# A change to a kernel

A Trainium2 kernel in raw Bass. Each change is traced through the code before it is run; then its result is given, and at the end why.

## The inputs

From the reference program:

~~~python
D_MODEL = 1024
BATCH = 1
SEQ = 256
DEPTH = 2
N_META = 16
GRID_W = 64
BLOCK = 128
FRONT_PAD = BLOCK - N_META
EPS = 1e-6
D_FF = 4 * D_MODEL
A_HEADS = 4
A_DK = 128
A_DV = 128
A_CHUNK = 64
A_CONV = 5
A_QKW = A_HEADS * A_DK
A_VW = A_HEADS * A_DV
B_HEADS = 8
B_KV = 2
B_HD = 64
B_WIN = 128
B_QW = B_HEADS * B_HD
B_KVW = B_KV * B_HD
C_HEADS = 8
C_KV = 2
C_HD = 128
C_QW = C_HEADS * C_HD
C_KVW = C_KV * C_HD
ROPE_THETA = 10000.0
MIX_AB = A_VW + B_QW
AB_SIZES = (A_QKW, A_QKW, A_VW, A_VW, 2 * A_HEADS, 2 * A_HEADS, B_QW, B_KVW, B_KVW)
IN_AB = sum(AB_SIZES)
IN_C = C_QW + 2 * C_KVW
N_MEM = 256
NEG_INF = -1e30
HEAD_DIM = 64
ROPE_DIM = HEAD_DIM // 4
ROPE_THETA_2 = 500000.0
A_HEADS_2 = 8
A_WIDTH = A_HEADS_2 * HEAD_DIM
MOBA_BLOCK = 256
MOBA_TOPK = 3
MOBA_QCHUNK = 32
B_GROUPS = 8
B_WIDTH = B_GROUPS * HEAD_DIM
GMLP_CHUNK = 128
GLA_HEADS = 4
GLA_DK = (D_MODEL // 2) // GLA_HEADS
GLA_DV = D_MODEL // GLA_HEADS
GLA_LOWRANK = 16
GLA_TAU = 16.0
GLA_CHUNK = 64
def setup_inputs(seed=0):
    out = dict(first_inputs(seed))
    for name, value in second_inputs(seed + 1).items():
        if name != "x":
            out[name + "_2"] = value
    return out
def setup_inputs(seed=0):
    import zlib
    import numpy as np
    out = dict(_drawn_inputs(seed))
    spreads = {}
    factors = {'attn_norm_g': 3.498,
     'a_out_norm_g': 5.881,
     'b_q_norm_g': 8.0,
     'b_k_norm_g': 8.0,
     'b_sink': 8.0,
     'c_q_norm_g': 8.0,
     'c_k_norm_g': 8.0,
     'norm_mix_2': 3.08,
     'norm_mem_q_2': 8.0,
     'norm_mem_kv_2': 8.0,
     'norm_ffn_2': 3.991,
     'ev_q_gain_2': 8.0,
     'ev_k_gain_2': 8.0,
     'ev_b_s_2': 8.0,
     'ev_ln_g_2': 8.0,
     'ev_ln_b_2': 8.0,
     'od_b_g_2': 8.0,
     'od_o_gain_2': 7.978,
     'xa_q_gain_2': 8.0,
     'xa_k_gain_2': 8.0}
    for name, (base, spread) in spreads.items():
        noise = np.random.default_rng([zlib.crc32(name.encode()), seed]).standard_normal(out[name].shape)
        drawn = base * np.exp(spread * noise) if base else spread * noise
        out[name] = jnp.asarray(drawn.astype(out[name].dtype))
    for name, factor in factors.items():
        out[name] = (out[name] * factor).astype(out[name].dtype)
    return out
~~~

## The kernel

This version passes the check below. Parts that the changes do not touch are left out, as marked.

~~~python
from contextlib import ExitStack
import numpy as np
import concourse.bass as bass
from concourse import mybir
F32, F32R, I32 = mybir.dt.float32, mybir.dt.float32r, mybir.dt.int32
ALU, ACT, AX = mybir.AluOpType, mybir.ActivationFunctionType, mybir.AxisListType
P = 128
D = 1024
KD = D // P
NMETA, SEQ, GRID_W = 16, 256, 64
T = NMETA + SEQ
REAL = slice(NMETA, T)
TILES = [(0, NMETA), (NMETA, NMETA + P), (NMETA + P, T)]
WINDOW = 128
BLOCK = 512
# ... lines 16 to 37 left out
    for base in (0, 64):
# ... lines 39 to 62 left out
    early = {}
# ... lines 64 to 73 left out
        at, place = 0, {}
# ... lines 75 to 80 left out
    def __init__(self, first, blocks, up=None, down=None, token_blocks=(), done=None):
        self.first, self.blocks, self.n, self.up, self.down = first, blocks, len(blocks), up, down
        self.token_blocks, self.done = token_blocks, done
def weight_plan(w):
    phases, at = {}, 0
# ... lines 86 to 89 left out
        phases[name] = Phase(at, blocks, **more)
# ... lines 91 to 129 left out
    for layer in range(2):
# ... lines 131 to 133 left out
LATE_ROWS = {"conv": 0, "a_out": 60, "b_q": 61, "b_k": 62, "c_q": 63, "c_k": 64, "ev_q": 65, "ev_k": 66,
             "xa_q": 67, "xa_k": 71, "od_o": 75, "od_b": 83}
# ... lines 136 to 140 left out
def program(nc, w, out):
    phases, n_blocks = weight_plan(w)
    (_, C), (_, E) = shape_constants()
    (cw, ew) = (sum(n for _, n in C.values()), sum(n for _, n in E.values()))
    with ExitStack() as ctx:
# ... lines 146 to 154 left out
        a_hi, a_lo = sb("a_hi", [P, KD, T], F32R), sb("a_lo", [P, KD, T], F32R)
        cst = sb("cst", [P, cw])
        early = sb("early", [P, KD * SEQ])
# ... lines 158 to 167 left out
        psum = [ctx.enter_context(nc.psum_tensor(f"ps{i}", [P, 512], F32)) for i in range(8)]
        tile_bank, b4, b5, b6, b7 = psum[:4], psum[4], psum[5], psum[6], psum[7]
# ... lines 170 to 192 left out
        hn_sq, hn_r, hn_n, hn_t = area(work, 0, 2, 512), area(work, 1024, 2, T), area(work, 1568, 2, T), area(work, 2112, 2, T)
# ... lines 194 to 196 left out
        gain_rows, late_rows = area(mx, 3 * D, P), area(mx, 3 * D + P, P)
# ... lines 198 to 216 left out
        a_log, dt_bias, sink = area(small, 256, 8), area(small, 264, 8), area(small, 272, 8)
# ... lines 218 to 229 left out
        wg1, wg2 = area(small, 300, KD, 16), area(mx, 13312, BLOCK)
# ... lines 231 to 234 left out
        x_in, ident_in, cst_in, gains_in, rows_in, misc_in, late_in, mem_in, ws_in, wg_in = (
            sem(n) for n in "x_in ident_in cst_in gains_in rows_in misc_in late_in mem_in ws_in wg_in".split())
# ... lines 237 to 240 left out
        operand_high, operand_split = sem("operand_high"), sem("operand_split")
# ... lines 242 to 245 left out
        hn_squared, hn_summed, hn_ln, hn_rs, hn_scaled = (
            sem(n) for n in "hn_squared hn_summed hn_ln hn_rs hn_scaled".split())
        hn_swapped, hn_roped, hn_gated = sem("hn_swapped"), sem("hn_roped"), sem("hn_gated")
        at_scored, at_biased, at_max, at_exp, at_prob = (
            sem(n) for n in "at_scored at_biased at_max at_exp at_prob".split())
        at_turned, at_copied, at_summed = sem("at_turned"), sem("at_copied"), sem("at_summed")
# ... lines 252 to 276 left out
        def quarter(part, b, q):
            return part[:, q].rearrange("p (k n) -> p k n", n=(2 if wide[b] else 1) * P)
        def attention_out(operand, x):
            return operand[x["parts"], x["chunks"], x["tokens"]]
        def attention_bank(x, v):
            n = x["chunks"].stop - x["chunks"].start
            return tile_bank[v % 3][x["parts"], 0:n * P].rearrange("p (c q) -> p c q", q=P)[:, :, 0:x["nq"]]
        def g_out(c):
            return gt[:, c].rearrange("p (g i) -> p g i", g=4)
        def ev_fill(i):
            return 4 + 3 * i // 2, 4 + 3 * (i + 1) // 2
        def window_units():
# ... lines 289 to 293 left out
        DELTA_BANKS = ((b4, b5, b6, b7), tuple(tile_bank))
# ... lines 295 to 318 left out
        def first_of(name):
            return phases[name].first
        block = ctx.enter_context(nc.Block())
        @block.sync
        def _(sp):
            sp.dma_start(x_rows, w["x"][0].rearrange("(m p) d -> p m d", p=P)).then_inc(x_in, 16)
            for i, name in enumerate(("attn_norm_g", "mlp_norm_g", "norm_mix_2", "norm_mem_q_2", "norm_mem_kv_2", "norm_ffn_2")):
                sp.dma_start(gain_rows[16 * i:16 * i + 16], w[name].rearrange("l (k p) -> (l k) p", p=P))\
# ... lines 327 to 332 stand in the diff
                for into, width, source in loads:
                    chunks = source.shape[1]
                    slot = raw[:, b % 2]
                    if wide[b]:
                        target = slot.rearrange("p (k two) n -> p k (two n)", two=2)[:, 0:chunks]
                    else:
                        target = slot[:, 0:chunks, into:into + width]
                    sp.dma_start(target, source).then_inc(raw_in[b % 2], 16)
            for name, ph in phases.items():
# ... lines 342 to 349 left out
                        load(ph.first + i, ph.blocks[i])
                else:
                    for i, loads in enumerate(ph.blocks):
# ... lines 353 to 358 stand in the diff
            def split_ready(b, q, g=None):
                pe.wait_ge(low_split, looped(4 * b + q + 1, 4 * LOOP_BLOCKS, g))
            def transposed_tile(q, x, ts, bank, ready=None):
# ... lines 362 to 368 stand in the diff
                return mm
            def token_tile(q, n_quarters, n, x, ts, bank, at):
                for k in range(KD):
                    for i, (ux, wx) in enumerate(((0, w_hi), (0, w_lo), (1, w_hi))):
                        mm = pe.matmul(bank[:, at:at + n_quarters * n].rearrange("p (q n) -> p q n", n=n), x[ux][:, k, ts],
                                       wx[:, q:q + n_quarters, k * P:k * P + n],
                                       start=k == 0 and i == 0, stop=k == KD - 1 and i == 2)
# ... lines 376 to 379 left out
            def block_t(b, x, ts, ready=None, norm=None, then=None, g=None):
                for t in range(4):
                    if t == 2 and norm is not None:
                        norm_sum(norm)
                        if then is not None:
                            then()
                    tile_t(b, t, x, ts, ready if t == 0 else None, g)
            def tile_t(b, t, x, ts, ready=None, g=None):
                split_ready(b, t, g)
                bank_free(b, t, g)
                transposed_tile(t, x, ts, tile_bank[t], ready).then_inc(tile_summed, 1)
            def block_wide(b, unit, chunks, ts, ready, g=None):
                n = ts.stop - ts.start
                for t in range(8):
# ... lines 394 to 398 left out
                    for k in range(chunks):
                        if t == 0:
                            pe.wait_ge(operand_split, looped(ready + k + 1, 4 * LOOP_UNITS, g))
# ... lines 402 to 410 left out
            def tile_v(b, t, x, offset):
# ... lines 412 to 415 left out
                token_tile(t // 2 * 2, 2, P, x, slice(at_, at_ + P), tile_bank[t], 0).then_inc(tile_summed, 1)
# ... lines 417 to 434 left out
            ropes = [0]
            def hn_sum(u_, tiles, n, matrix):
                pe.wait_ge(hn_squared, u_ + 1)
# ... lines 438 to 443 left out
            def hn_swap(u_, r, n, swap):
                pe.wait_ge(hn_scaled, u_ + 1)
# ... lines 446 to 449 left out
            def head_norms(units, swap=None, between=None):
                base, r0 = hn[0], ropes[0]
                for i, (tiles, n, matrix) in enumerate(units):
                    hn_sum(base + i, tiles, n, matrix)
                    if swap is not None and i >= 1:
                        hn_swap(base + i - 1, r0 + i - 1, units[i - 1][1], swap)
                    if between is not None:
                        between(i)
                if swap is not None:
                    hn_swap(base + len(units) - 1, r0 + len(units) - 1, units[-1][1], swap)
                    ropes[0] += len(units)
                hn[0] += len(units)
            at = [0]
            def attention(units, following):
                base, split0, n = at[0], op[0], len(units)
# ... lines 465 to 472 left out
                def turn(i):
# ... lines 474 to 477 left out
                    for c, (rows, first, _) in enumerate(x["keys"]):
                        mm = pe.transpose((b6, b7)[v % 2][0:rows, c * P:c * P + x["nq"]],
                                          at_p[0:x["nq"], v % 3, first:first + rows], ident[0:x["nq"], 0:x["nq"]])
                    mm.then_inc(at_turned, 1)
                def values(i):
                    x, v = units[i], base + i
                    pe.wait_ge(at_copied, v + 1)
                    if i >= 3:
                        pe.wait_ge(operand_split, split0 + i - 2)
                    nv = len(x["keys"][0][2])
                    for r in range(nv):
                        for c, (rows, _, vs) in enumerate(x["keys"]):
                            mm = pe.matmul(tile_bank[v % 3][x["parts"], r * P:r * P + x["nq"]], vs[r],
                                           at_pt[0:rows, v % 2, c, 0:x["nq"]], start=c == 0,
                                           stop=c == len(x["keys"]) - 1)
                    mm.then_inc(at_summed, 1)
                pe.wait_ge(tile_read, tile_at[first_of(following)])
                for k in range(n + 5):
# ... lines 496 to 498 left out
                        turn(k - 3)
                    if k >= 5:
# ... lines 501 to 512 stand in the diff
                    block_t(first + 1, u, ts, g=g)
                    block_wide(first + 2, 0, 4, ts, base, g)
                    block_t(first + 3, u, ts, g=g)
                    block_wide(first + 4, 1, 4, ts, base + 4, g)
                last = first + phases[name].n - 3
                block_t(last, u, ts)
                for i in (N_UNITS - 2, N_UNITS - 1):
# ... lines 520 to 526 stand in the diff
                    b += 1
                    if i % 2 == 0 and i >= 2:
                        block_wide(b, i // 2 - 1, 4, ts, base + 2 * i - 4)
# ... lines 530 to 538 stand in the diff
                    if i >= 2:
                        pe.wait_ge(M["d_copied"], i - 1)
                    if i == 0:
                        pe.wait_ge(hn_scaled, hn[0])
                    for h in range(A_HEADS):
                        mm = pe.transpose((b4, b5)[i % 2][0:e - s, h * P:(h + 1) * P],
                                          qkv[:, source + h, s:e], ident)
# ... lines 546 to 555 left out
                for c, (s, e) in enumerate(TILES):
# ... lines 557 to 559 left out
                    for d in range(2):
                        rows, kk, kq, _ = DELTA_BANKS[d]
# ... lines 562 to 653 left out
            def linear_attention(memory_tiles):
# ... lines 655 to 683 left out
                for c in range(4):
                    half, cs = slice(64 * (c % 2), 64 * (c % 2) + 64), slice(64 * c, 64 * c + 64)
# ... lines 686 to 689 left out
                    for h in range(4):
                        for r in range(2):
                            vs = slice((2 * h + r) * P, (2 * h + r + 1) * P)
# ... lines 693 to 722 left out
            for k in range(KD):
                ks = slice(k * P, (k + 1) * P)
                turn_rows(tile_bank, [(0, NMETA, meta_rows[0:NMETA, ks])]
                          + [(NMETA + m * P, P, x_rows[:, m, ks]) for m in range(2)])
            pe.wait_ge(turn_read, n_turn[0])
            def turn_late_rows():
                pe.wait_ge(rows_in, 16 * N_ROW_LOADS)
# ... lines 730 to 736 stand in the diff
            b = first_of("ab_kvb")
            for t in range(3):
                split_ready(b, t if t < 2 else 3)
                bank_free(b, t)
                transposed_tile(t, u, full, tile_bank[t]).then_inc(tile_summed, 1 if t < 2 else 2)
            pe.wait_ge(tile_read, tile_at[b + 1])
            for m, (s, e) in enumerate(TILES):
# ... lines 744 to 747 left out
            pe.wait_ge(hn_scaled, hn[0])
# ... lines 749 to 751 left out
            for m, h in window_units():
                lo, hi = TILES[m]
                half = slice(64 * (h % 2), 64 * (h % 2) + 64)
                g = h // 4
                units.append(dict(
# ... lines 757 to 770 stand in the diff
                    norm_turn(rs, [0, 16, 144])
            pe.wait_ge(mem_in, 16)
            for k in range(KD):
                turn_rows((b4, b5), [(m * P, P, mem_rows[:, m, k * P:k * P + P]) for m in range(2)])
            b = first_of("c_kv")
            for t in range(2):
                split_ready(b, t)
                bank_free(b, t)
                transposed_tile(t, u, slice(0, T), tile_bank[t]).then_inc(tile_summed, 1)
# ... lines 780 to 785 left out
            token_tile(2, 2, P, u, slice(0, P), tile_bank[3], 0).then_inc(tile_summed, 1)
# ... lines 787 to 791 left out
            pe.wait_ge(hn_roped, ropes[0])
            pe.wait_ge(tile_read, tile_at[b + 1])
            units = []
            for m in range(2):
                for h in range(8):
                    g = h // 4
                    units.append(dict(
# ... lines 799 to 808 stand in the diff
                    block_t(b, u, REAL, ready=ready, norm=REAL)
                    norm_turn(rs, [16, 144])
                    block_t(b + 1, u, REAL)
                    block_v(b + 2, u, NMETA)
                    block_t(b + 3, u, REAL)
# ... lines 814 to 823 left out
                pe.wait_ge(operand_split, op[0])
# ... lines 825 to 831 left out
                if layer == 0:
                    memory_tiles(0, 4)
                    head_norms([(1, SEQ, blk64)] * 8, table("swap_halves"), between=lambda i: memory_tiles(*ev_fill(i)))
                    pe.wait_ge(hn_roped, ropes[0])
                    units = []
                    for m in range(2):
                        for h in range(8):
                            half = slice(64 * (h % 2), 64 * (h % 2) + 64)
                            units.append(dict(
                                q=[mq[half, h // 2, m * P:m * P + P]], k=[mk[half, h // 2, 0:(m + 1) * P]], nq=P,
# ... lines 842 to 856 stand in the diff
                units = []
                for m in range(2):
                    for h in range(4):
                        units.append(dict(
                            q=[xq[:, 2 * h + c, m * P:m * P + P] for c in range(2)],
                            k=[xk[:, 2 * h + c] for c in range(2)], nq=P, nk=SEQ, parts=slice(0, P),
# ... lines 863 to 869 stand in the diff
        def _(act):
            op, fin, step = [0], [0], [0]
            def link(ins):
                step[0] += 1
                ins.then_inc(act_step, 1)
                act.wait_ge(act_step, step[0])
            def split_high(b, q, g=None):
# ... lines 877 to 882 left out
                act.activation(quarter(w_hi, b, q), raw_quarter(b, q), ACT.Copy).then_inc(high_split, 1)
# ... lines 884 to 891 left out
            def finish_chunk(k, norm, ready, ts, source=None):
# ... lines 893 to 895 left out
                act.wait_ge(*ready)
                act.activation(u_hi[:, k, ts], x, ACT.Copy, scale=gain(norm, k)).then_inc(operand_high, 1)
# ... lines 898 to 902 left out
            def norm_rs(target, n, scale=1.0 / D):
                norms[0] += 1
                act.wait_ge(norm_summed, norms[0])
                act.activation(target, b7[:, 0:n], ACT.Ln, bias=eps, scale=scale).then_inc(norm_ln, 1)
# ... lines 907 to 913 stand in the diff
                    v = base + i
                    act.wait_ge(*wait)
                    if v >= 2:
                        act.wait_ge(hn_summed, v - 1)
                    act.activation(hn_sq[:, v % 2, 0:columns], source, ACT.Square).then_inc(hn_squared, 1)
                def scale(i):
# ... lines 920 to 926 stand in the diff
                    act.wait_ge(hn_ln, v + 1)
                    act.activation(hn_r[:, v % 2, 0:tokens], hn_r[:, v % 2, 0:tokens], ACT.Exp, scale=-0.5)\
                        .then_inc(hn_rs, 1)
                square(0)
                for i in range(n):
                    if i + 1 < n:
                        square(i + 1)
                    scale(i)
                    if between is not None:
                        between(i)
                hn[0] += n
            at = [0]
            def attention(units):
                base, n = at[0], len(units)
# ... lines 941 to 953 left out
                def copy(i):
# ... lines 955 to 958 left out
                    rows = x["rows"]
                    c = 0
                    while c < len(rows):
# ... lines 962 to 964 left out
                        ins = act.activation(at_pt[0:rows[c], v % 2, c:e, 0:x["nq"]],
# ... lines 966 to 968 left out
                    ins.then_inc(at_copied, 1)
                def result(i):
                    x, v = units[i], base + i
                    act.wait_ge(at_summed, v + 1)
                    act.activation(attention_out(a_hi, x), attention_bank(x, v), ACT.Copy).then_inc(operand_high, 1)
# ... lines 974 to 987 left out
            def mlp_relu(name, norm, ts):
                first, base, f0 = phases[name].first, op[0], ff[0]
                def up(b, unit, g=None):
                    for t in range(4):
                        act.wait_ge(ff_ready, looped(f0 + 4 * unit + t + 1, 4 * LOOP_UNITS, g))
                        act.activation(a_hi[:, 4 * (unit % 2) + t, ts], ff_a[:, t % 2, ts], ACT.Copy).then_inc(operand_high, 1)
# ... lines 994 to 1061 left out
            act.wait_ge(hn_scaled, hn[0])
            for g in range(2):
                for half in range(2):
                    ins = act.activation(kdup[64 * half:64 * half + 64, g], kb[64 * g:64 * g + 64], ACT.Copy)
            ins.then_inc(M["kv_dup"], 1)
            act.wait_ge(misc_in, 16 * N_MISC_LOADS)
            attention([dict(nq=TILES[m][1] - TILES[m][0], nk=T, kind="window", head=h, rows=[16, P, P],
                            parts=slice(64 * (h % 2), 64 * (h % 2) + 64), chunks=slice(4 + h // 2, 5 + h // 2),
# ... lines 1070 to 1078 left out
            for i, (m, source) in enumerate(delta_turns()):
                n = TILES[m][1] - TILES[m][0]
                act.wait_ge(M["d_turned"], i + 1)
                act.activation((v_tok if source == 8 else k_tok)[0:n, m], (b4, b5)[i % 2][0:n, 0:4 * P].rearrange(
                    "p (h d) -> p h d", h=4), ACT.Copy).then_inc(M["d_copied"], 1)
# ... lines 1084 to 1086 left out
            for c, (s, e) in enumerate(TILES):
# ... lines 1088 to 1094 left out
                for level in range(1, n_levels(n)):
                    for d in range(2):
                        act.wait_ge(M["d_w"], step_at(c, level, d) + 1)
                        act.activation(wt[d][0:n, 0:4 * n], DELTA_BANKS[d][3][0:n, 0:4 * n], ACT.Copy)\
                            .then_inc(M["d_w_copied"], 1)
            act.wait_ge(tile_read, tile_at[phases["ab_qkvz"].first] + 16)
# ... lines 1101 to 1113 stand in the diff
            norm_rs(rs, T)
            mlp_relu("mlp0", "attn1", slice(0, T))
            norm_rs(rs, T)
            stream("c_q", nothing)
            for k in range(KD):
# ... lines 1119 to 1125 left out
            b = tile_at[phases["c_q"].first]
# ... lines 1127 to 1133 left out
            for layer in range(2):
                def memory_operand():
                    for k in range(KD):
                        act.activation(a_hi[:, k, 0:SEQ], memory[:, k], ACT.Copy, scale=gain(f"memkv{layer}", k))\
                            .then_inc(operand_high, 1)
# ... lines 1139 to 1143 left out
                if layer == 0:
# ... lines 1145 to 1161 left out
                    head_norms([(x[:, i], SEQ, 1.0 / 64, SEQ, (tile_read, first + 4 * j + i + 1))
                                for j, x in enumerate((mq, mk)) for i in range(4)],
                               between=lambda i: memory_tiles(*ev_fill(i)))
                    attention([dict(nq=P, nk=(m + 1) * P, kind="causal", rows=[P] * (m + 1),
                                    parts=slice(64 * (h % 2), 64 * (h % 2) + 64), chunks=slice(h // 2, h // 2 + 1),
# ... lines 1167 to 1172 left out
                    act.activation(g_var, g_var, ACT.Exp, scale=-0.5).then_inc(M["g_ln"], 1)
                    for c in range(2):
                        act.wait_ge(M["g_read"], c + 1)
                        act.activation(a_hi[:, 4:8, 16 + c * P:16 + (c + 1) * P], g_out(c), ACT.Copy)\
                            .then_inc(operand_high, 1)
# ... lines 1178 to 1227 left out
        def _(dve):
# ... lines 1229 to 1247 left out
            def low_part(target, source, high):
                op[0] += 1
                dve.wait_ge(operand_high, op[0])
                dve.tensor_tensor(target, source, high.bitcast(F32), ALU.subtract).then_inc(operand_split, 1)
            def finish_low(k, norm, ts, source=None):
                op[0] += 1
                dve.wait_ge(operand_high, op[0])
                dve.scalar_tensor_tensor(u_lo[:, k, ts], hidden[:, k, ts], gain(norm, k),
                                         u_hi[:, k, ts].bitcast(F32), ALU.mult, ALU.subtract).then_inc(operand_split, 1)
# ... lines 1257 to 1260 left out
            def turn_rs(target, n):
                turns[0] += 1
                dve.wait_ge(rs_turned, turns[0])
                dve.tensor_copy(target, b6[:, 0:n * P].rearrange("p (m c) -> p m c", c=P)[:, :, 0]).then_inc(rs_tok_ready, 1)
# ... lines 1265 to 1270 left out
            def scaled_tokens(target, t, gt, column):
                dve.wait_ge(tile_summed, gt + 1)
                dve.tensor_scalar(target, tile_bank[t][:, 0:HALF], column, None, ALU.mult).then_inc(tile_read, 1)
# ... lines 1274 to 1278 left out
            hn, ropes, gated = [0], [0], [0]
            def head_norms(units, rope=None, gate=None, ts=slice(0, T), between=None):
                base, r0, n = hn[0], ropes[0], len(units)
                chunk = [0]
                def scale(i):
                    sources, gains_, targets = units[i]
                    v = base + i
                    dve.wait_ge(hn_rs, v + 1)
                    if rope is not None and r0 + i >= 2:
                        dve.wait_ge(hn_swapped, r0 + i - 1)
                    for source, g, target in zip(sources, gains_, targets):
                        w_ = source.shape[1]
                        if rope is not None:
                            target = hn_n[:, (r0 + i) % 2, 0:w_]
                        ins = dve.scalar_tensor_tensor(target, source, g, hn_r[:, v % 2, 0:w_], ALU.mult, ALU.mult)
                    ins.then_inc(hn_scaled, 1)
                def rotate(i):
                    r, target = r0 + i, units[i][2][0]
                    w_ = target.shape[1]
                    cos, sin = rope[i]
                    dve.wait_ge(hn_scaled, base + i + 1)
                    dve.tensor_tensor(target, hn_n[:, r % 2, 0:w_], cos, ALU.mult)
# ... lines 1301 to 1333 stand in the diff
                base, n = at[0], len(units)
                def maximum(i):
                    x, v = units[i], base + i
                    q, s, nk = slice(0, x["nq"]), v % 2, x["nk"]
                    dve.wait_ge(at_scored, v + 1)
                    logits = (b4, b5)[s][q, 0:nk]
                    if x["kind"]:
                        if v >= 2:
                            dve.wait_ge(at_exp, v - 1)
                        if x["kind"] == "window":
                            ins = dve.scalar_tensor_tensor(at_s[q, s, 0:nk], x["bias"][q], x["slope"], logits,
                                                           ALU.mult, ALU.add)
                        else:
                            ins = dve.tensor_tensor(at_s[q, s, 0:nk], logits, x["bias"], ALU.add)
# ... lines 1348 to 1384 left out
            def mlp_relu(name, norm, ts):
                first, base, f0 = phases[name].first, op[0], ff[0]
                def low(unit, t, g):
                    k = 4 * (unit % 2) + t
                    dve.wait_ge(operand_high, looped(base + 4 * unit + t + 1, 4 * LOOP_UNITS, g))
                    dve.tensor_tensor(a_lo[:, k, ts], ff_a[:, t % 2, ts], a_hi[:, k, ts].bitcast(F32), ALU.subtract)\
                        .then_inc(operand_split, 1)
# ... lines 1392 to 1465 left out
            dve.tensor_scalar(col("b_q"), col("b_q"), 64.0 ** -0.5, None, ALU.mult)
            dve.tensor_scalar(col("c_q"), col("c_q"), 128.0 ** -0.5, None, ALU.mult)
            dve.tensor_scalar(col("ev_q"), col("ev_q"), 64.0 ** -0.5, None, ALU.mult)
            dve.tensor_scalar(late[:, LATE_ROWS["xa_q"]:LATE_ROWS["xa_q"] + 4],
                              late[:, LATE_ROWS["xa_q"]:LATE_ROWS["xa_q"] + 4], 256.0 ** -0.5, None,
                              ALU.mult).then_inc(turn_read, 1)
# ... lines 1472 to 1480 left out
                dve.wait_ge(tile_read, tile_at[phases["ab_qkvz"].first] + c + 1)
                link(dve.tensor_scalar(qkv[:, c], xa[:, c, 0:T], col("conv", c), None, ALU.mult))
                for j in range(1, 5):
                    ins = dve.scalar_tensor_tensor(qkv[:, c], xa[:, c, j:j + T], col("conv", 12 * j + c), qkv[:, c],
                                                   ALU.mult, ALU.add)
# ... lines 1486 to 1666 left out
            for layer in range(2):
# ... lines 1668 to 1748 left out
                else:
# ... lines 1750 to 1768 left out
                        dve.tensor_scalar(la[:, h], (b5, b6)[h % 2][:, 0:SEQ], col("od_b", h), None, ALU.add)\
# ... lines 1770 to 1779 left out
                    ins.then_inc(M["l_scan"], 1)
# ... lines 1781 to 1797 left out
                    for c in range(4):
# ... lines 1799 to 1801 left out
                        if c < 3:
                            dve.wait_ge(M["l_ds"], c + 1)
                            for half in range(2):
                                new = (b4, b5)[half][:].rearrange("p (h v) -> p h v", h=2)
                                part = l_state[:, 2 * half:2 * half + 2]
                                if c == 0:
                                    ins = dve.tensor_copy(part, new)
                                else:
# ... lines 1810 to 1813 left out
                                    ins = dve.tensor_tensor(part, part, new, ALU.add)
                            ins.then_inc(M["l_dsr"], 1)
# ... lines 1816 to 1818 left out
                    head_norms([([lo_t[:, 2 * h + r] for r in range(2)], [col("od_o", 2 * h + r) for r in range(2)],
                                 [lo_t[:, 2 * h + r] for r in range(2)]) for h in range(4)],
                               gate=[lr[:, c] for c in range(8)], ts=REAL)
# ... lines 1822 to 1830 left out
                for x, g, between in ((xk, "xa_k", second_xq), (xq, "xa_q", None)):
                    head_norms([([x[:, 2 * h + r] for r in range(2)], [col(g, 2 * layer + r) for r in range(2)],
                                 [x[:, 2 * h + r] for r in range(2)]) for h in range(4)], between=between)
                attention([dict(nq=P, nk=SEQ, kind=None, parts=slice(0, P), chunks=slice(2 * h, 2 * h + 2),
                                tokens=slice(16 + m * P, 16 + (m + 1) * P)) for m in range(2) for h in range(4)])
                residual(f"x_out{layer}", f"ffn{layer}", REAL)
                rms_ready()
                mlp_swiglu(f"swiglu{layer}", "mix1" if layer == 0 else None, REAL)
            closing(2 + 2 * KD)
# ... lines 1840 to 1865 stand in the diff
                    pool.wait_ge(norm_summed, n)
                for k in range(KD):
                    f = fin[0]
# ... lines 1869 to 1871 left out
                        pool.tensor_copy(square_sum[:, ts], squares[:, f % 2, ts]).then_inc(sum_added, 1)
                    else:
                        pool.wait_ge(sum_added, f)
# ... lines 1875 to 1880 stand in the diff
                    mask = early_table(f"level{level}")[0:n, 0:n].unsqueeze(1).to_broadcast([n, 4, n])
                    for d in range(2):
                        if level == 0:
# ... lines 1884 to 1896 left out
            def later(target, source):
                pool.dma_start(target, source).then_inc(late_in, 16)
# ... lines 1899 to 1905 left out
            pool.wait_ge(turn_read, 2 + 2 * KD)
# ... lines 1907 to 1913 left out
            pool.wait_ge(turn_read, 2 + 2 * KD + 4)
# ... lines 1915 to 1926 left out
    (tables, _), (early, _) = shape_constants()
# ... lines 1928 to 1934 left out
~~~

## The check

Each version is built for the chip and then run in the instruction-level simulator with its race detector on. The run must end, and the outputs must be finite and agree with the reference within bounds. A version can fail by a data race, a semaphore race, a deadlock, NaN or inf, wrong values, a read of memory that it has not written, or a refusal by the build. The simulator fills memory that was never written with NaN and refuses most reads of bytes that still belong to an earlier tile. The race detector takes semaphore waits and drains, with what follows from them, as order. Queue order serves between TensorE's matmuls and transposes, except in the row-tile case below; on another engine it does not order a compute instruction's write after an earlier compute instruction's read, whatever the distance. It also counts as data races, when nothing orders them, two engines on one PSUM bank and 32-partition quadrant, reads included; two matmuls from different row tiles of one tiling mode into one bank and quadrant; and two Pool instructions in which different Q7 cores both read or both write the same 16 partitions, the cores being counted from each operand's start partition. A wait on an engine's compute instruction covers its earlier compute instructions. Most reads of SBUF or PSUM bytes last written under another tensor's name are refused, padding included.

## Change 1, to the kernel above

~~~diff
--- before.py
+++ after.py
@@ -327,6 +327,20 @@
                     .then_inc(gains_in, 16)
             sp.dma_start(meta_rows[0:NMETA], w["meta_tokens"]).then_inc(x_in, 16)
             sp.dma_start(ident, w["shape_tables"][:, 0:P]).then_inc(ident_in, 16)
+            def rows(target, at, n, source):
+                sp.dma_start(target[at:at + n], source).then_inc(rows_in, 16)
+            def late_parameters():
+                R = LATE_ROWS
+                rows(late_rows, R["conv"], 60, w["conv_w_a"].rearrange("o j (t p) -> (o j t) p", p=P))
+                for name, key in (("a_out", "a_out_norm_g"), ("c_q", "c_q_norm_g"), ("c_k", "c_k_norm_g")):
+                    rows(late_rows, R[name], 1, w[key])
+                for name, key in (("b_q", "b_q_norm_g"), ("b_k", "b_k_norm_g"), ("ev_q", "ev_q_gain_2"), ("ev_k", "ev_k_gain_2")):
+                    for half in range(2):
+                        rows(late_rows[:, 64 * half:64 * half + 64], R[name], 1, w[key])
+                for name, key in (("xa_q", "xa_q_gain_2"), ("xa_k", "xa_k_gain_2")):
+                    rows(late_rows, R[name], 4, w[key].rearrange("l (r p) -> (l r) p", p=P))
+                rows(late_rows, R["od_o"], 8, w["od_o_gain_2"].rearrange("o h (r p) -> (o h r) p", p=P))
+                rows(late_rows, R["od_b"], 4, w["od_b_g_2"].rearrange("o (r p) -> (o r) p", p=P))
             def load(b, loads, g=None):
                 if b >= 2:
                     sp.wait_ge(low_split, looped(4 * (b - 1), 4 * LOOP_BLOCKS, g))
@@ -353,6 +367,7 @@
                         load(ph.first + i, loads)
                         if ph.first + i == 0:
                             sp.dma_start(cst[:, P:cw], w["shape_tables"][:, P:cw]).then_inc(cst_in, 16)
+                            late_parameters()
         @block.tensor
         def _(pe):
             op = [0]
@@ -362,7 +377,7 @@
                 n = ts.stop - ts.start
                 for k in range(KD):
                     if ready is not None:
-                        pe.wait_ge(operand_split, ready + k + 1)
+                        pe.wait_ge(operand_split, ready[k])
                     for i, (wx, ux) in enumerate(((w_hi, 0), (w_hi, 1), (w_lo, 0))):
                         mm = pe.matmul(bank[:, 0:n], wx[:, q, k * P:(k + 1) * P], x[ux][:, k, ts],
                                        start=k == 0 and i == 0, stop=k == KD - 1 and i == 2)
@@ -501,12 +516,11 @@
                         values(k - 5)
                 at[0] += n
                 op[0] += n
-            def out_product(name, ts):
-                pe.wait_ge(operand_split, op[0])
+            def out_product(name, ts, ready):
                 for i in range(phases[name].n):
-                    block_t(phases[name].first + i, a, ts)
+                    block_t(phases[name].first + i, a, ts, ready=ready if i == 0 else None)
             def mlp_relu(name, ts):
-                first, ready = phases[name].first, hidden_ready()
+                first, ready = phases[name].first, chunks_ready()
                 base = op[0]
                 block_t(first, u, ts, ready=ready, norm=ts)
                 with pe.Fori(0, (N_UNITS - 2) // LOOP_UNITS) as g:
@@ -520,7 +534,7 @@
                     block_wide(last + i - N_UNITS + 3, i, 4, ts, base + 4 * i)
                 op[0] += D_FF // P
             def mlp_swiglu(name, ts):
-                b, ready = phases[name].first, hidden_ready()
+                b, ready = phases[name].first, chunks_ready()
                 base = op[0]
                 for i in range(D_FF2 // HALF):
                     block_t(b, u, ts, ready=ready if i == 0 else None, norm=ts if i == 0 else None)
@@ -530,9 +544,9 @@
                         b += 1
                 block_wide(b, D_FF2 // UNIT, D_FF2 % UNIT // P, ts, base + D_FF2 // UNIT * 4)
                 op[0] += D_FF2 // P
-            def hidden_ready():
-                op[0] += KD
-                return op[0] - KD
+            def chunks_ready(n=KD):
+                op[0] += n
+                return [op[0] - n + k + 1 for k in range(n)]
             def gated_delta():
                 for i, (m, source) in enumerate(delta_turns()):
                     s, e = TILES[m]
@@ -730,7 +744,7 @@
                 turn_rows((b4,), [(0, N_LATE_ROWS, late_rows[0:N_LATE_ROWS])])
             full = slice(0, T)
             pe.wait_ge(cst_in, 16)
-            block_t(first_of("ab_qkvz"), u, full, ready=hidden_ready(), norm=full, then=turn_late_rows)
+            block_t(first_of("ab_qkvz"), u, full, ready=chunks_ready(), norm=full, then=turn_late_rows)
             for i in range(1, 4):
                 block_t(first_of("ab_qkvz") + i, u, slice(0, T))
             block_t(first_of("ab_qb"), u, slice(0, T))
@@ -757,14 +771,14 @@
                     q=[qb[half, h // 2, lo:hi]], k=[kdup[half, g]], nq=hi - lo, nk=T, parts=half,
                     keys=[(e - s, s, [vb[0:e - s, c, 64 * g:64 * g + 64]]) for c, (s, e) in enumerate(TILES)]))
             attention(units, "ab_out")
+            window_ready = op[0]
             pe.wait_ge(M["silu_done"], 12)
             head_norms([(1, T, ones)] * 8)
             gated_delta()
             head_norms([(1, T, ones)] * 4)
-            op[0] += 4
-            out_product("ab_out", slice(0, T))
+            out_product("ab_out", full, chunks_ready(4) + [window_ready] * 4)
             mlp_relu("mlp0", full)
-            ready = hidden_ready()
+            ready = chunks_ready()
             for i in range(2):
                 block_t(first_of("c_q") + i, u, REAL, ready=ready if i == 0 else None, norm=full if i == 0 else None)
                 if i == 0:
@@ -799,10 +813,10 @@
                         q=[qc[:, h, m * P:m * P + P]], k=[kc[:, g]], nq=P, nk=T, parts=slice(0, P),
                         keys=[(e - s, s, [vc[0:e - s, c, g * P:g * P + P]]) for c, (s, e) in enumerate(TILES)]))
             attention(units, "c_out")
-            out_product("c_out", REAL)
+            out_product("c_out", REAL, [op[0] - 7 + h for h in range(8)])
             mlp_relu("mlp1", REAL)
             for layer in range(2):
-                ready = hidden_ready()
+                ready = chunks_ready()
                 name = ("ev_in", "od_in")[layer]
                 b = first_of(name)
                 if layer == 0:
@@ -842,15 +856,17 @@
                                 nk=(m + 1) * P, parts=half,
                                 keys=[(P, c * P, [mv[:, c, 64 * h:64 * h + 64]]) for c in range(m + 1)]))
                     attention(units, "mix_out0")
+                    ready = [op[0] - 6 + 2 * k for k in range(4)]
                     spatial_gating()
                     op[0] += 2
+                    ready += [op[0]] * 4
                 else:
                     linear_attention(memory_tiles)
                     head_norms([(2, SEQ, ones)] * 4)
-                    op[0] += 8
-                out_product(f"mix_out{layer}", REAL)
+                    ready = chunks_ready()
+                out_product(f"mix_out{layer}", REAL, ready)
                 b = first_of(f"xq{layer}")
-                block_t(b, u, REAL, ready=hidden_ready(), norm=REAL)
+                block_t(b, u, REAL, ready=chunks_ready(), norm=REAL)
                 head_norms([(2, SEQ, ones)] * 4, between=lambda t: tile_t(b + 1, t, u, REAL))
                 head_norms([(2, SEQ, ones)] * 4)
                 pe.wait_ge(hn_scaled, hn[0])
@@ -863,7 +879,7 @@
                             keys=[(P, c * P, [xv[:, c, (2 * h + r) * P:(2 * h + r + 1) * P] for r in range(2)])
                                   for c in range(2)]))
                 attention(units, f"x_out{layer}")
-                out_product(f"x_out{layer}", REAL)
+                out_product(f"x_out{layer}", REAL, [op[0] - 3 + k // 2 for k in range(KD)])
                 mlp_swiglu(f"swiglu{layer}", REAL)
             closing()
         @block.scalar
@@ -907,7 +923,7 @@
                 act.wait_ge(norm_ln, norms[0])
                 act.activation(target, target, ACT.Exp, scale=-0.5).then_inc(rs_ready, 1)
             hn = [0]
-            def head_norms(units, between=None):
+            def head_norms(units, between=None, used=lambda v, i: (hn_scaled, v - 1)):
                 base, n = hn[0], len(units)
                 def square(i):
                     source, columns, _, tokens, wait = units[i]
@@ -920,7 +936,9 @@
                     _, _, mean, tokens, _ = units[i]
                     v = base + i
                     act.wait_ge(hn_summed, v + 1)
-                    if v >= 2:
+                    if i >= 2:
+                        act.wait_ge(*used(v, i))
+                    elif v >= 2:
                         act.wait_ge(hn_scaled, v - 1)
                     act.activation(hn_r[:, v % 2, 0:tokens], (b4, b5)[v % 2][:, 0:tokens], ACT.Ln, bias=eps,
                                    scale=mean).then_inc(hn_ln, 1)
@@ -1101,13 +1119,17 @@
             act.activation(za, za, ACT.Silu).then_inc(M["silu_r"], 1)
             log_and_exp()
             def gated_norms(units, chunk_of):
-                head_norms(units)
-                for c in chunk_of:
-                    gated[0] += 1
-                    act.wait_ge(hn_gated, gated[0])
-                    act.activation(a_hi[:, c, gts], hn_t[:, (gated[0] - 1) % 2, 0:gts.stop - gts.start], ACT.Copy)\
-                        .then_inc(operand_high, 1)
-                    op[0] += 1
+                chunks, g0, per = list(chunk_of), gated[0], len(chunk_of) // len(units)
+                def high(i):
+                    for c in chunks[i * per:(i + 1) * per]:
+                        gated[0] += 1
+                        act.wait_ge(hn_gated, gated[0])
+                        act.activation(a_hi[:, c, gts], hn_t[:, (gated[0] - 1) % 2, 0:gts.stop - gts.start], ACT.Copy)\
+                            .then_inc(operand_high, 1)
+                        op[0] += 1
+                head_norms(units, between=lambda i: high(i - 1) if i else None,
+                           used=lambda v, i: (hn_gated, g0 + (i - 1) * per))
+                high(len(units) - 1)
             gated, gts = [0], slice(0, T)
             gated_norms([(o_delta[:, h], T, 1.0 / P, T, (M["d_o_read"], 6)) for h in range(4)], range(4))
             residual("ab_out", "mlp0", slice(0, T))
@@ -1301,33 +1323,45 @@
                     dve.wait_ge(hn_swapped, r + 1)
                     link(dve.tensor_tensor(hn_t[:, r % 2, 0:w_], (b6, b7)[r % 2][:, 0:w_], sin, ALU.mult))
                     dve.tensor_tensor(target, target, hn_t[:, r % 2, 0:w_], ALU.add).then_inc(hn_roped, 1)
+                def gate_source(i):
+                    dve.wait_ge(hn_squared, base + i + 1)
+                    sources, gains_, targets = units[i]
+                    for k, (source, g, target) in enumerate(zip(sources, gains_, targets)):
+                        ins = dve.scalar_tensor_tensor(target, source, g, gate[i * len(sources) + k], ALU.mult, ALU.mult)
+                    ins.then_inc(hn_scaled, 1)
                 def gates(i):
                     dve.wait_ge(hn_scaled, base + i + 1)
+                    dve.wait_ge(hn_rs, base + i + 1)
                     for target in units[i][2]:
                         c = gated[0]
                         if chunk[0] >= 2:
                             dve.wait_ge(operand_split, op[0])
                         w_ = target.shape[1]
-                        dve.tensor_tensor(hn_t[:, c % 2, 0:w_], target, gate[chunk[0]], ALU.mult).then_inc(hn_gated, 1)
+                        dve.tensor_tensor(hn_t[:, c % 2, 0:w_], target, hn_r[:, (base + i) % 2, 0:w_], ALU.mult)\
+                            .then_inc(hn_gated, 1)
                         gated[0] += 1
                         chunk[0] += 1
                         if chunk[0] >= 2:
                             low(chunk[0] - 2, c - 1)
                 def low(k, c):
                     low_part(a_lo[:, k, ts], hn_t[:, c % 2, 0:ts.stop - ts.start], a_hi[:, k, ts])
-                for i in range(n):
-                    scale(i)
-                    if rope is not None and i >= 1:
-                        rotate(i - 1)
-                    if between is not None:
-                        between(i)
-                if rope is not None:
-                    rotate(n - 1)
-                    ropes[0] += n
                 if gate is not None:
+                    gate_source(0)
                     for i in range(n):
+                        if i + 1 < n:
+                            gate_source(i + 1)
                         gates(i)
                     low(chunk[0] - 1, gated[0] - 1)
+                else:
+                    for i in range(n):
+                        scale(i)
+                        if rope is not None and i >= 1:
+                            rotate(i - 1)
+                        if between is not None:
+                            between(i)
+                    if rope is not None:
+                        rotate(n - 1)
+                        ropes[0] += n
                 hn[0] += n
             at = [0]
             def attention(units):
@@ -1840,26 +1874,6 @@
         @block.gpsimd
         def _(pool):
             fin = [0]
-            def rows(target, at, n, source):
-                pool.dma_start(target[at:at + n], source).then_inc(rows_in, 16)
-            R = LATE_ROWS
-            rows(late_rows, R["conv"], 60, w["conv_w_a"].rearrange("o j (t p) -> (o j t) p", p=P))
-            for name, key in (("a_out", "a_out_norm_g"), ("c_q", "c_q_norm_g"), ("c_k", "c_k_norm_g")):
-                rows(late_rows, R[name], 1, w[key])
-            for name, key in (("b_q", "b_q_norm_g"), ("b_k", "b_k_norm_g"), ("ev_q", "ev_q_gain_2"), ("ev_k", "ev_k_gain_2")):
-                for half in range(2):
-                    rows(late_rows[:, 64 * half:64 * half + 64], R[name], 1, w[key])
-            for name, key in (("xa_q", "xa_q_gain_2"), ("xa_k", "xa_k_gain_2")):
-                rows(late_rows, R[name], 4, w[key].rearrange("l (r p) -> (l r) p", p=P))
-            rows(late_rows, R["od_o"], 8, w["od_o_gain_2"].rearrange("o h (r p) -> (o h r) p", p=P))
-            rows(late_rows, R["od_b"], 4, w["od_b_g_2"].rearrange("o (r p) -> (o r) p", p=P))
-            def misc(target, source):
-                pool.dma_start(target, source).then_inc(misc_in, 16)
-            misc(early[:, 0:ew], w["early_tables"])
-            misc(a_log, w["a_log"].rearrange("o d h -> (o d h)").partition_broadcast(P))
-            misc(dt_bias, w["dt_bias"].rearrange("o d h -> (o d h)").partition_broadcast(P))
-            misc(sink, w["b_sink"].rearrange("o h -> (o h)").partition_broadcast(P))
-            misc(wg1, w["od_w_g1_2"][0].rearrange("(k p) r -> p k r", p=P))
             def add_squares(ts=slice(0, T)):
                 n = fin[0] // KD
                 if n >= 1:
@@ -1875,6 +1889,13 @@
                         pool.tensor_tensor(square_sum[:, ts], square_sum[:, ts], squares[:, f % 2, ts], ALU.add)\
                             .then_inc(sum_added, 1)
             add_squares()
+            def misc(target, source):
+                pool.dma_start(target, source).then_inc(misc_in, 16)
+            misc(early[:, 0:ew], w["early_tables"])
+            misc(a_log, w["a_log"].rearrange("o d h -> (o d h)").partition_broadcast(P))
+            misc(dt_bias, w["dt_bias"].rearrange("o d h -> (o d h)").partition_broadcast(P))
+            misc(sink, w["b_sink"].rearrange("o h -> (o h)").partition_broadcast(P))
+            misc(wg1, w["od_w_g1_2"][0].rearrange("(k p) r -> p k r", p=P))
             for c, (s, e) in enumerate(TILES):
                 n = e - s
                 for level in range(n_levels(n)):
~~~

### Trace

1. Hunks in order.
 - SP gains `rows` and `late_parameters`: DMAs into `late_rows`, semaphore `rows_in`.
 - `late_parameters()` is called after block 0's load and the `cst` load.
 - `transposed_tile` waits on `ready[k]` rather than `ready + k + 1`.
 - `out_product` loses `pe.wait_ge(operand_split, op[0])` and passes a per-chunk list to its first block. It touches `tile_bank`, `a_hi`, `a_lo`.
 - `hidden_ready` becomes `chunks_ready`, used by the MLPs, `ab_qkvz`, `c_q`, the layer inputs and `xq`.
 - `ab_out`, `c_out`, `mix_out`, `x_out` get explicit lists.
 - ACT `head_norms` gains `used`, the guard on `hn_r`; `gated_norms` interleaves its high copies.
 - DVE gated norms are split into `gate_source` (in place, `hn_scaled`) and `gates` (times `hn_r` into `hn_t`, `hn_gated`).
 - Pool loses the row loads and issues `misc` loads after `add_squares`.

2. Row loads. The count is 1 + 3 + 8 + 2 + 1 + 1 = 16 DMAs of +16, the same set as removed. The reader waits `rows_in, 16 * N_ROW_LOADS`, the full total, so no partial count matters. SP blocks only in `load` for `b >= 2`; these DMAs follow block 0, ahead of any such wait. Closed.

3. `misc` loads. Could Pool's `add_squares` need something that needs `misc_in`? It needs ACT's squares of the first norm; ACT's printed `act.wait_ge(misc_in, 16 * N_MISC_LOADS)` comes much later, before window attention. No printed cycle. The wait guarding Pool's own read of `early_table` is not printed, and the set of loads and their total are unchanged.

4. `chunks_ready(8)` with `op` = 0 gives 1, 2, ..., 8 and `op` = 8. The old form gave `0 + k + 1`. Same values in the MLPs. Closed.

5. Gated norms: does `gate_source` read a finished gate and a source already squared? It waits `hn_squared, base + i + 1`. ACT increments that after `Silu ... M["silu_r"]`, which is earlier on ACT, and a wait covers earlier instructions. The square of the unit's source is the awaited instruction, so the in-place overwrite follows its read. For two sources per unit, one `square` covers both (512 columns). Closed for the delta; the code computing `lr` is left out.

6. `hn_r` reuse. Unit i writes `hn_r[v % 2]` after `hn_gated >= g0 + (i - 1) * per`. With per = 2: i = 2 waits g0 + 2, unit 0's two chunks; i = 3 waits g0 + 4. These are exactly the readers of unit i - 2. For i = 0, 1 the older unit is in an earlier call. After a gated call, `hn_scaled` no longer shows that `hn_r` was read, but `high(len(units) - 1)` makes ACT wait for every `hn_gated` before its next call. Closed.

7. Could it deadlock with per = 2? DVE: sources 0 and 1, then `gates(0)`, whose second chunk leads to `low(0)` and waits for `operand_high`. ACT: square 0, square 1, scale 0, square 2 (waits unit 0's sum), scale 1 (`hn_scaled, v - 1` = base, already reached), `high(0)`. That releases `low(0)`. Middle trip: scale 2 waits g0 + 2, already reached; `high(1)` waits g0 + 3 and g0 + 4. DVE's chunk 3 waits only for its own `low(1)`, whose high part came from `high(0)`. The last `high(3)` follows the loop. No cycle in the printed waits.

8. Lists against data. `c_out`: 16 units, m outer, h inner; chunk h is complete after unit 8 + h, count op - 16 + 9 + h = op - 7 + h. `mix_out0`: chunk k completes with m = 1, h = 2k + 1, op - 6 + 2k. `x_out`: 8 units, m = 1, h: op - 3 + h, with `k // 2`. `ab_out`: four delta counts, then `window_ready` for chunks 4 to 7. So each operand chunk is written before its read. Operands close.

9. The deleted wait had a second effect to test: does it also free the PSUM banks? Attention results sit in `tile_bank[v % 3]`. ACT reads that bank in `result` (`attention_bank(x, v)` into `a_hi`), and a later subtraction signals `operand_split`. `values` itself frees a bank by `operand_split, split0 + i - 2`, so `operand_split` is that bank's release.

10. Run `c_out`. Window attention has 24 units, so v runs 24 to 39 here. The last `values` (i = 15) waits `split0 + 13` = op - 3. Units 37, 38, 39, in banks 1, 2, 0, may still be unread. PE then enters `block_t(..., ready=...)`, t = 0: `split_ready`, `bank_free`, then `pe.wait_ge(operand_split, ready[0])` = op - 7, already met. The matmul for k = 0 has `start=True` and writes `tile_bank[0][:, 0:256]`. Unit 39's result is in that bank, with its release at count op. The k = 7 wait for op comes after the k = 0 to 6 writes.

11. Do other waits close it? `pe.wait_ge(tile_read, tile_at[first_of(following)])` sits before the attention loop and counts block tiles; the printed attention code uses `operand_split` for its results. `bank_free`'s body is left out, but it takes a block and tile. `split_ready` waits on `low_split`: if DVE split this block's weights only after its attention results, that wait would cover them. That placement is left out. `w_hi` quarters free up once the preceding block's tiles are summed, well before attention ends, and the raw slots are double-buffered, so splitting ahead is possible; starting the product per chunk would gain nothing otherwise.

12. Other products. `x_out0`: units v = 56 to 63, the last in bank 0, `ready[0]` = op - 3: same exposure. `x_out1`: v = 69 is in bank 0, and op - 3 covers only through 68: same. `ab_out` has the delta between: PE's `hn_sum` waits on `hn_squared`, which ACT gives after `d_o_read` 6, so its banks are drained. `mix_out0` has `spatial_gating` between, mostly unseen.

13. Weighing: counts, operands and gated norms hold. The exposed access is PE's first `c_out` matmul into bank 0 while ACT or its low-part reader still uses unit 39's result. The PSUM page says two engines on one bank and quadrant collide, and nothing printed orders this pair. Only an unseen late weight split could save it. Forecast: a data race at `c_out`, ahead of any wrong values.

Verdict before the run: it fails with a data race (chance of passing: 30 in 100).

### Result

The version failed with a data race.

~~~text
PsumBankConflict: PSUM bank conflict (core 0): Activation READ(ps0) and the earlier PE WRITE(ps0) both use PSUM bank 0, partitions 0-31, and nothing orders them: the earlier instruction is PE instruction #3526 and engine Activation is only synchronized with PE instructions through #3524.
Prior Instruction I-3904 :  PE Matmult out=[dt.float32@ps0_set:[[512, 128], [1, 256]]] in=[dt.float32r@a_lo_set+16:[[2176, 128], [1, 256]], dt.float32r@w_hi_set:[[4096, 128], [1, 128]]] start_tensor_calc=False stop_tensor_calc=False tile_size=(128, 128) tile_position=(0, 0) 
Current Instruction I-13785 : ACT Activation wait:S[at_summed]>=40 out=[dt.float32r@a_hi_set+2048:[[2176, 128], [1, 128]]] in=[dt.float32@ps0_set:[[512, 128], [1, 128]], 0, 1, 0] func=ActivationFunctionType.Copy  update:S[operand_high]++1
~~~

## Trying a fix

Steps 9 to 13 found this: ACT's `at_summed>=40` read of `ps0` is unit 39's `result`; PE's write is `c_out`'s k = 0 matmul with `a_lo`. Repair: attention results in banks 1 to 3, so tile 0 keeps its per-chunk start and its last wait releases the rest.

~~~diff
--- before.py
+++ after.py
@@ -281,5 +281,5 @@
         def attention_bank(x, v):
             n = x["chunks"].stop - x["chunks"].start
-            return tile_bank[v % 3][x["parts"], 0:n * P].rearrange("p (c q) -> p c q", q=P)[:, :, 0:x["nq"]]
+            return tile_bank[1 + v % 3][x["parts"], 0:n * P].rearrange("p (c q) -> p c q", q=P)[:, :, 0:x["nq"]]
         def g_out(c):
             return gt[:, c].rearrange("p (g i) -> p g i", g=4)
@@ -503,5 +503,5 @@
                     for r in range(nv):
                         for c, (rows, _, vs) in enumerate(x["keys"]):
-                            mm = pe.matmul(tile_bank[v % 3][x["parts"], r * P:r * P + x["nq"]], vs[r],
+                            mm = pe.matmul(tile_bank[1 + v % 3][x["parts"], r * P:r * P + x["nq"]], vs[r],
                                            at_pt[0:rows, v % 2, c, 0:x["nq"]], start=c == 0,
                                            stop=c == len(x["keys"]) - 1)
~~~

Bank 0 is then free during attention, and `ready[7]` equals `op[0]` for `c_out` and both `x_out` products, so tiles 1 to 3 follow every result. Bank count and reuse distance stay at three. The new risk is bank 3: `spatial_gating` or a left-out reader may use it, or may name `tile_bank[v % 3]` directly. The `tile_read` wait before attention likely covers its earlier block use. A pass is more likely than not. Chance of passing: 76 in 100.

The patched version passed the check.

The run confirms that the check accepts attention results in banks 1 to 3; the patched version was not run on a chip. It cures the fault: no wait is added, and the per-chunk lists and three-bank rotation stay, so nothing of the change is given up. The forecast's `tile_read` remark and bank 3 risk rested on left-out lines. No run tested `c_out`, `x_out0` or `x_out1` alone; no printed place needs more.

## Why change 1 failed

The deciding rule is that two engines on one PSUM bank and quadrant need an order between them, even when both touch it for different purposes. It comes from the check's text and from the Trainium skill's page on PSUM. Before the change, `pe.wait_ge(operand_split, op[0])` held PE until the attention results had been drained. That page reports a collision error and wrong data on trn2, and a matmul landing first also overwrites the result, so a chip could be harmed.

The trace in hindsight. The forecast was right. Steps 9 and 10 decided it. Recounted, these hold: 16 row loads, op - 7 + h for `c_out`, op - 3 + h for `x_out`, release through v = 36.

Step 11 left open whether `low_split` or `bank_free` orders the pair; the result shows that neither does. Steps 3, 5, 11 and 12 leaned on left-out lines, and `spatial_gating` stayed open; the patched version's pass reports no fault there. The exposures at `x_out0` (v = 63) and `x_out1` (v = 69) were not reached in the failing run. The patched version lacks them, since bank 0 holds no attention result.

To carry over. When one full semaphore wait is replaced by per-chunk operand waits, check what else the old wait released: list the buffers and PSUM banks whose last readers it covered, and compare them with every one that the following instructions write before another wait covers those readers.
